# A change to a kernel

A Trainium2 kernel in raw Bass. Each change is traced through the code before it is run; then its result is given, and at the end why.

## The inputs

From the reference program:

~~~python
D_MODEL = 1024
BATCH = 1
SEQ = 512
DEPTH = 1
HEAD_DIM = 64
BLOCK_Q = 128
RMS_EPS = 1e-6
NEG_INF = -1e30
TINY = 1e-30
FOX_HEADS = 4
FORGET_BIAS_INIT = 3.0
DIL_WINDOWS = (128, 512, 2048)
DIL_RATES = (1, 4, 16)
DIL_HEADS_PER_GROUP = 2
DIL_HEADS = DIL_HEADS_PER_GROUP * len(DIL_WINDOWS)
NSA_HEADS = 6
NSA_KV_GROUPS = 2
NSA_CMP_BLOCK = 32
NSA_CMP_STRIDE = 16
NSA_CMP_HIDDEN = 256
NSA_SEL_BLOCK = 64
NSA_SEL_TOPK = 8
NSA_WINDOW = 512
FORCE_SCORE = 1e6
ALIBI_HEADS = DIL_HEADS + NSA_HEADS
D_FF = 2816
CONV_WIDTH = 3
FOX_W = FOX_HEADS * HEAD_DIM
DIL_W = DIL_HEADS * HEAD_DIM
NSA_W = NSA_HEADS * HEAD_DIM
NSA_KV_W = NSA_KV_GROUPS * HEAD_DIM
IN_SPLITS = (FOX_W, FOX_W, FOX_W, FOX_HEADS,
             DIL_W, DIL_W, DIL_W,
             NSA_W, NSA_KV_W, NSA_KV_W, NSA_KV_W, NSA_KV_W, NSA_KV_W, NSA_KV_W, NSA_HEADS * 3,
             3 * D_MODEL)
D_IN = sum(IN_SPLITS)
D_CONV = 512
CONV_GROUPS = 8
HG_HEADS = 4
HG_KD = 128
HG_VD = 128
CHUNK = 32
def setup_inputs(seed=0):
    out = dict(first_inputs(seed))
    for name, value in second_inputs(seed + 1).items():
        if name != "x":
            out[name + "_2"] = value
    return out
def setup_inputs(seed=0):
    import zlib
    import numpy as np
    out = dict(_drawn_inputs(seed))
    spreads = {}
    factors = {'norm1_g': 2.678,
     'cmp_pe': 4.601,
     'conv_gain_2': 32.67,
     'hg_lb_logits_2': 5.667,
     'hg_gain_2': 50.961,
     'norm_f_2': 21.362,
     'norm2_g': 3.677,
     'conv_b': 5.22,
     'norm_ffn_2': 18.71}
    for name, (base, spread) in spreads.items():
        noise = np.random.default_rng([zlib.crc32(name.encode()), seed]).standard_normal(out[name].shape)
        drawn = base * np.exp(spread * noise) if base else spread * noise
        out[name] = __import__('jax').numpy.asarray(drawn.astype(out[name].dtype))
    for name, factor in factors.items():
        out[name] = (out[name] * factor).astype(out[name].dtype)
    return out
~~~

## The kernel

This version passes the check below. Parts that the changes do not touch are left out, as marked.

~~~python
from contextlib import ExitStack
from math import prod
import numpy as np
import concourse.bass as bass
from concourse import mybir
ALU = mybir.AluOpType
ACT = mybir.ActivationFunctionType
F32 = mybir.dt.float32
U32 = mybir.dt.uint32
U16 = mybir.dt.uint16
AX = mybir.AxisListType.X
P = 128
S = 512
# ... lines 14 to 24 left out
ROWS_OF = (((0, 0), (0, 1), (1, 0)), ((2, 0), (3, 0), (3, 1)))
# ... lines 26 to 86 left out
                ct[:, par, i, hh, :31] = np.where(d >= 0, np.float32(-SLOPE[2 * (2 * hh + par) + 1]) * d.astype(np.float32), NEG)
                cm[:, par, i, hh, :31] = d >= 0
    c[:, CON["ctab"]:CON["ctab"] + 768] = ct.reshape(P, 768)
    c[:, CON["cmask"]:CON["cmask"] + 768] = cm.reshape(P, 768)
    c[:, CON["hmask"]:CON["hmask"] + P] = (p[:, None] // 32 == p[None, :] // 32) & (p[:, None] <= p[None, :])
    c[:, CON["smask"]:CON["smask"] + 512] = np.arange(512) % 32 != 0
    c[:, CON["blk"]:CON["blk"] + P] = (p[:, None] // 64 == p[None, :] // 64) / 64.0
    c[:, CON["all"]:CON["all"] + P] = 1 / 128.0
    return c
def weight_tiles(a):
    def cut(w, c0, n):
        return [(w.rearrange("(c p) n -> p c n", p=P)[:, :, c0:c0 + n], 8, 0, n)]
    def quarters(w, c0, n=D):
        return [([(w.rearrange("(c p) n -> p c n", p=P)[:, k:k + 4, c:c + 512], 4, 0, 512)], 512)
                for k in (0, 4) for c in range(c0, c0 + n, 512)]
    w_in, w_in2 = a["w_in"], a["w_in_2"]
    tiles = [(cut(w_in, c0, n), 256) for _, c0, n in FEAT1]
    tiles += [(cut(w_in, c0, n), 256) for c0, n, _ in TOK1]
    for w in (a["cmp_k_w1"], a["cmp_v_w1"]):
        for half in range(2):
            tiles.append(([(w.rearrange("(c p) n -> p c n", p=P)[:, half * 8:half * 8 + 8, :], 8, 0, 256)], 256))
    for j, w in enumerate((a["w_pa"], a["w_pb"], a["w_pc"])):
        tiles += [(cut(w_in, GATES + j * D + m4 * 256, 256), 256) for m4 in range(4)]
        n = PART_W[j]
        for c0 in range(0, D, n):
            tiles.append(([(w.rearrange("(c p) n -> p c n", p=P)[:, :, c0:c0 + n], BRANCH[j][1], 0, n)], n))
    tiles += quarters(a["w_o"], 0)
    for j in range(5):
        tiles += [t for c0 in (0, FF) for t in quarters(a["w_up"], c0 + j * 512, 512)]
    tiles += [(cut(a["w_up"], c0 + FF - 256, 256), 256) for c0 in (0, FF)]
    for half in range(2):
        for k0, kn in DOWN:
            tiles.append(([(a["w_down"].rearrange("(c p) n -> p c n", p=P)
                            [:, k0:k0 + kn, half * 512:half * 512 + 512], kn, 0, 512)], 512))
    tiles += [(cut(w_in2, c0, 256), 256) for c0 in (2048, 2304, 1536, 1792)]
    tiles += quarters(w_in2, 2560, 512)
    tiles += [(cut(w_in2, c0, 256), 256) for c0 in (3072, 3328)]
    for j in range(2):
        tiles += [(cut(w_in2, s * 512 + j * 256, 256), 256) for s in (0, 1, 2)]
    tiles += quarters(a["w_out_2"], 0)
    tiles += [(cut(a["peer_wq_2"], c * 256, 256), 256) for c in range(8)]
    return tiles
def heads_of():
    heads = []
    for h in range(4):
        heads.append(("fox", h, (h // 2, h % 2), h // 2, h * 64, h * 64, (0, None)))
    for h in range(6):
        heads.append(("dil", h, (2 + h // 2, h % 2), 2 + h // 2, 256 + h * 64, 256 + h * 64,
                      (1 + h // 2, SLOPE[2 * h])))
    for h in range(6):
        heads.append(("sel", h, (5 + h // 2, h % 2), 5 + h // 3, 640 + (h // 3) * 64, 640 + h * 64,
                      (0, SLOPE[2 * h + 1])))
    for h in range(6):
        heads.append(("win", h, (5 + h // 2, h % 2), 7 + h // 3, 768 + (h // 3) * 64, 640 + h * 64,
                      (0, SLOPE[2 * h + 1])))
    return heads
HEADS = heads_of()
ALPHA = 24
BESIDE = {}
for _u, _p in ([(u, ("gate", 0, m)) for m, u in enumerate((0, 1, 2, 4, 6, 8, 11, 15))]
               + [(13, ("turned", 0, 0))] + [(21 + m // 2, ("part", 0, m)) for m in range(8)]
               + [(23 + m, ("gate", 1, m)) for m in range(8)] + [(27, ("turned", 1, 0))]
               + [(31 + m // 3, ("part", 1, m)) for m in range(8)]
               + [(u, ("gate", 2, m)) for m, u in enumerate((34, 35, 36, 38, 39, 41, 43, 45))]):
    BESIDE.setdefault(_u, []).append(_p)
MIXER = [("keys", 0), ("cc", 0), ("keys", 1), ("ch", 0), ("rows", 0), ("cb", 0), ("osq", 0), ("keys", 2), ("sq", 0),
         ("sq", 1), ("on", 0), ("cc", 1), ("cn", 0), ("cn", 1), ("rows", 1), ("ch", 1), ("osq", 1), ("keys", 3),
         ("cb", 1), ("on", 1), ("rows", 2), ("osq", 2), ("sq", 2), ("sq", 3), ("rows", 3), ("cn", 2), ("cn", 3),
         ("on", 2), ("osq", 3), ("on", 3)]
UNITS = [(n, hd, il) for n, hd in enumerate(HEADS) for il in range(GB)]
HEAD = {"best": 5.0, "pairs": 3.3, "numbers": 4.4}
FEW = 4
KEEP = 16 * FEW + (16 - FEW) * FEW
LEAD = []
KEPT = 16
def expert_steps(g):
    t0 = GB * g
    head = [[(part, t, h, HEAD[part]) for h in range(0, 8, 2) for part in HEAD] + [("picked", t, 0, 0.3), ("gates", t, 0, 0.7)]
            for t in (t0, t0 + 1)]
    jobs = [[("job", t, which * P + k, 1.8) for k in range(P)] for t, which in ROWS_OF[g]]
# ... lines 167 to 186 stand in the diff
            steps.append(job)
            if later and n % 10 == 0:
                steps.append(later.pop(0))
    else:
# ... lines 191 to 199 stand in the diff
            if n % 4 == 1:
                steps.append(jobs[1].pop(0))
        for n, job in enumerate(jobs[1]):
            steps.append(job)
            if later and (n < 3 or n > 5 and n % 8 == 2):
                steps.append(later.pop(0))
        steps += jobs[2] + [("out", t, 0, 3.0) for t in DENSE]
        assert not spreads[0]
    assert not later
    return steps
EXPERTS = [expert_steps(g) for g in range(NG)]
class Signal:
    def __init__(self, sem, by=1):
        self.sem, self.by, self.n, self.at = sem, by, 0, {}
    def mark(self, *key):
        self.n += self.by
        self.at[key] = self.n
        return self.sem, self.by
    def __getitem__(self, key):
        return self.sem, self.at.get(key if isinstance(key, tuple) else (key,), 0)
class Rehearsal:
    def op(self, *args, **kwargs):
        return self
    matmul = transpose = activation = copy = tensor_copy = tensor_tensor = tensor_scalar = op
    tensor_reduce = tensor_tensor_reduce = scalar_tensor_tensor = tensor_tensor_scan = op
    reciprocal = memset = copy_predicated = max = max_index = match_replace = op
    dma_start = indirect_dma_start = then_inc = wait_ge = op
class Waits:
    def __init__(self, e, real):
        self.e, self.real, self.past = e, real, {}
    def wait_ge(self, sem, value):
        if self.real:
            assert value > 0, sem
            if self.past.get(id(sem), 0) < value:
                self.past[id(sem)] = value
                self.e.wait_ge(sem, value)
def build(nc, a):
    ctx = ExitStack()
    with ctx:
        signals = []
        def signal(name, by=1):
            s = Signal(ctx.enter_context(nc.semaphore(name)), by)
            signals.append(s)
            return s
        banks = [ctx.enter_context(nc.psum_tensor(f"bank{i}", [P, 512], F32)) for i in range(8)]
        top = [0]
        def buf(name, *shape, at=None, dt=F32):
            n = prod(shape)
            words = n if dt == F32 else n // 2
            if at is None:
                at = top[0]
                top[0] += (words + 7) // 8 * 8
            assert at % 8 == 0 and at + words <= WORDS, (name, at, words)
            v = nc.alloc_sbuf_tensor_at(name, [P, n], dt, offset=ORIGIN + 4 * at)[:, :]
            if len(shape) == 2:
                v = v.rearrange("p (a b) -> p a b", a=shape[0])
            elif len(shape) == 3:
                v = v.rearrange("p (a b c) -> p a b c", a=shape[0], b=shape[1])
            elif len(shape) == 4:
                v = v.rearrange("p (a b c d) -> p a b c d", a=shape[0], b=shape[1], c=shape[2])
            return v
        X = buf("X", GB, D)
        ht_at = top[0]
        HT = buf("HT", 8, T)
        COLS = buf("COLS", NCOL)
        FIX = buf("FIX", 258)
        IDENT, IOTA, EPS, LESS = FIX[:, 0:128], FIX[:, 128:256], FIX[:, 256:257], FIX[:, 257:258]
        SS = buf("SS", 32)
        ring_at = top[0]
        ring = [buf(f"W{i}", 2048) for i in range(RING)]
        xs_at = top[0]
        XS = [buf(f"XS{i}", D) for i in range(2)]
        kf_at = top[0]
        KF = buf("KF", 11, S)
        vt_at = top[0]
        VT = buf("VT", NT, 914)
        SEL = buf("SEL", 4, P)
        FC = buf("FC", S)
        HID = buf("HID", 2, 2, 62)
        KCT = buf("KCT", 62)
# ... lines 280 to 404 left out
        p_top, d_exp, a_exp = signal("pe_top"), signal("dve_expert"), signal("act_expert")
# ... lines 406 to 429 left out
        def number(t, i):
            return ROWS_OF[t // GB].index((t, i // P)) * P + i % P
# ... lines 432 to 464 left out
        def tensor(e, real):
# ... lines 466 to 472 left out
            def side():
                steps = EXPERTS[state["side"]]
                cost = steps[state["at"]][3]
                state["at"] += 1
                if state["at"] == len(steps):
                    state["side"] = None
                return cost
            def settle(step, *key):
                if state["side"] is not None:
                    at = EXPERTS[state["side"]].index(step)
# ... lines 483 to 694 left out
            def beside(g, what, j, m):
# ... lines 696 to 703 left out
                elif what == "turned":
                    for t in range(GB):
# ... lines 706 to 708 left out
                        elif j == 1:
# ... lines 710 to 805 left out
            def mixer(g):
# ... lines 807 to 883 left out
                for what, n in MIXER:
                    if what == "keys":
                        keys(n)
                    elif what == "rows":
                        outputs(n)
                    elif what == "on":
                        normed(n)
                    elif what == "cn":
                        conv_norm(n)
                    elif what == "cc":
                        pair("cc", n, a_mix)
                    elif what in ("ch", "cb"):
# ... lines 896 to 898 left out
            def queries(g):
                norm(g, "gf2")
                ht_ready(g, "gf2")
                for c8 in range(9):
                    if g and c8 == 0:
                        state["until"] = len(EXPERTS[g - 1])
                    elif g and c8 == 3:
# ... lines 906 to 958 left out
            for g in range(NG):
# ... lines 960 to 967 left out
                if g + 1 < NG:
                    state["side"], state["at"], state["spent"] = g, LEAD[g], 0.0
                    state["until"] = EXPERTS[g].index(("job", GB * g, 2 * P - 1, 1.8))
            spread()
        def vector(e, real):
            w = Waits(e, real)
            state = {"side": None, "at": 0}
            def catch_up(*key):
                to = paced[key]
                if state["side"] is not None:
                    steps = EXPERTS[state["side"]]
                    while state["at"] < (len(steps) if to is None else to):
                        expert(state["side"], steps[state["at"]])
                        state["at"] += 1
                    if state["at"] == len(steps):
# ... lines 983 to 990 left out
            def norm(g, name):
# ... lines 992 to 1007 left out
                if name == "gf2":
                    for t in range(GB):
# ... lines 1010 to 1012 left out
                        elif g:
# ... lines 1014 to 1268 left out
            def mixer(g):
# ... lines 1270 to 1390 left out
                for what, n in MIXER:
                    if what == "keys":
                        keys(n)
                    elif what == "ch":
                        values(2 * n)
                        values(2 * n + 1)
                    elif what == "cb":
                        gated(2 * n)
                        gated(2 * n + 1)
                    elif what == "cn":
                        conv_norm(n)
                    elif what == "on":
                        normed(n)
                add_rows(g, "mix")
            def queries(g):
# ... lines 1406 to 1410 left out
                for step in EXPERTS[g][:LEAD[g]]:
                    if step[0] == "best":
                        catch_up("top", g, step[2] + 1)
                    elif g and step[0] == "job":
# ... lines 1415 to 1445 left out
                                    T16[:, j, 1, 0:FEW].unsqueeze(1).to_broadcast([P, 16 - FEW, FEW]),
                                    ALU.add).then_inc(*d_exp.mark("pair", t, h, j))
                w.wait_ge(*d_exp["top", t, h, "i2", 3])
                e.tensor_copy(IF, I16.rearrange("p l s a -> p (l s) a"))
                w.wait_ge(*d_exp["pair", t, h, 1])
                top_sixteen(("best", t, h), [(CSC[:, h + j, :], CIX[:, h + j, :], PAIR[j][:, 0:KEEP]) for j in range(2)])
            def numbers(g, t, h):
                w.wait_ge(*d_exp["best", t, h, "i2", 1])
                e.tensor_scalar(HLI[:, :, 0, :], CIX[:, h:h + 2, :], 4, None, ALU.logical_shift_right)
                e.tensor_scalar(HLI[:, :, 1, :], CIX[:, h:h + 2, :], 2, None, ALU.logical_shift_right).then_inc(
                    *d_exp.mark("hli", t, h))
                hl = HL.rearrange("p (l s j) -> p l s j", l=2, s=2)
                first, second = hl[:, :, 0, :], hl[:, :, 1, :]
                w.wait_ge(*d_exp["hli", t, h])
                e.scalar_tensor_tensor(first, HLI[:, :, 1, :], 12.0, HLI[:, :, 0, :], ALU.subtract, ALU.max).then_inc(
                    *d_exp.mark("first", t, h))
                w.wait_ge(*d_exp["first", t, h])
                e.tensor_scalar(EX[:, :, 0, :], first, 12.0, 48.0, ALU.mult, ALU.min).then_inc(
                    *d_exp.mark("past", t, h))
                w.wait_ge(*d_exp["past", t, h])
                e.scalar_tensor_tensor(EX[:, :, 1, :], first, 4.0, EX[:, :, 0, :], ALU.mult, ALU.add).then_inc(
                    *d_exp.mark("row", t, h))
                w.wait_ge(*d_exp["row", t, h])
                e.tensor_tensor(second, CIX[:, h:h + 2, :], EX[:, :, 1, :], ALU.subtract).then_inc(
                    *d_exp.mark("hl", t, h))
                w.wait_ge(*d_exp["hl", t, h])
                e.tensor_tensor(OH, HL.unsqueeze(2).to_broadcast([P, 64, 16]),
                                IOTA[:, 0:16].unsqueeze(1).to_broadcast([P, 64, 16]), ALU.is_equal).then_inc(
                                    *d_exp.mark("equal", t, h))
                w.wait_ge(*d_exp["equal", t, h])
                one_hot = OH.rearrange("p (l j) a -> p l j a", l=4)
                e.tensor_tensor(one_hot, one_hot, IF.unsqueeze(2).to_broadcast([P, 4, 16, 16]), ALU.mult).then_inc(
                    *d_exp.mark("pick", t, h))
                w.wait_ge(*d_exp["pick", t, h])
                e.tensor_reduce(EX.rearrange("p l s j -> p (l s j)"), OH, AX, ALU.add).then_inc(
                    *d_exp.mark("add", t, h))
                w.wait_ge(*d_exp["add", t, h])
                e.scalar_tensor_tensor(IX, EX[:, :, 0, :], 128.0, EX[:, :, 1, :], ALU.mult, ALU.add).then_inc(
                    *d_exp.mark("ex", t, h))
                w.wait_ge(*d_exp["ex", t, h])
                if g:
                    last = t - GB, (0 if t - GB in DENSE else P) + 16 * h + 31
                    w.wait_ge(*slot_in[slot_of(g - 1, number(*last))][("job",) + last])
                e.tensor_copy(EI[t % 2][:, 16 * h:16 * h + 32], IX.rearrange("p l j -> p (l j)")).then_inc(
                    *d_exp.mark("index", t, h))
            def spread(t, q):
                weighted = t == DENSE[1]
                if scalar_right(t, q) and not weighted:
                    return
                w.wait_ge(*a_wts["turned", t])
                if ones_before(t, q) is not None:
                    w.wait_ge(*p_wts[ones_before(t, q)])
                left, right = LEFT[ones_of(t, q)], RIGHT[ones_of(t, q)]
                if weighted:
                    for i in range(4):
                        n = 4 * q + i
                        k = e.tensor_scalar(left[:, i, :], IOTA, TURNED[t][:, 1, n:n + 1],
                                            TURNED[t][:, 0, n:n + 1], ALU.is_equal, ALU.mult)
                if not scalar_right(t, q):
                    k = e.tensor_tensor(right, IOTA.unsqueeze(1).to_broadcast([P, 4, P]),
                                        TURNED[t][:, 2, 4 * q:4 * q + 4].unsqueeze(2).to_broadcast([P, 4, P]),
                                        ALU.is_equal)
                k.then_inc(*d_wts.mark("ones", t, q))
            def out(t):
                w.wait_ge(*a_exp["ms", t])
                e.reciprocal(SS[:, 14:15], SS[:, 13:14]).then_inc(*d_exp.mark("rs", t))
                w.wait_ge(*d_exp["rs", t])
                w.wait_ge(*nf_in["nf"])
                e.scalar_tensor_tensor(SUM[t], SUM[t], SS[:, 14:15], NF, ALU.mult, ALU.mult).then_inc(
                    *d_exp.mark("out", t))
            def expert(g, step):
                kind, t, i, _ = step
                if kind == "job":
                    job(g, t, i)
                elif kind == "best":
                    best(g, t, i)
                elif kind == "pairs":
                    pairs(t, i)
                elif kind == "numbers":
                    numbers(g, t, i)
                elif kind == "spread":
                    spread(t, i)
                elif kind == "halves":
                    e.tensor_scalar(HALF_U[t][:, 0, :], EI[t % 2], 7, None, ALU.logical_shift_right)
                    e.tensor_scalar(HALF_U[t][:, 1, :], EI[t % 2], P - 1, None, ALU.bitwise_and).then_inc(
                        *d_wts.mark("half_u", t))
                    w.wait_ge(*d_wts["half_u", t])
                    e.tensor_copy(HALF[t], HALF_U[t]).then_inc(*d_wts.mark("half", t))
                elif kind == "out":
                    for half in range(2):
                        x = SUM[t][:, half * 512:half * 512 + 512]
                        w.wait_ge(*p_wts["rows", P - 1])
                        e.tensor_tensor(x, x, ps("sum", t, half)[:, :], ALU.add).then_inc(*d_exp.mark("sum", t, half))
                    out(t)
                elif kind == "picked":
                    gw = GW[t % 2].rearrange("p (h j) -> p h j", h=8)
                    w.wait_ge(*d_exp["best", t, 6, "m2", 1])
                    if t >= GB:
                        w.wait_ge(*d_exp["aw", t - GB])
                    e.tensor_tensor(gw, CSC, CSC[:, :, 0:1].to_broadcast([P, 8, 16]), ALU.subtract).then_inc(
                        *d_exp.mark("picked", t))
                else:
                    gw = GW[t % 2].rearrange("p (h j) -> p h j", h=8)
                    w.wait_ge(*a_exp["gate", t])
                    e.tensor_reduce(GM, gw, AX, ALU.add).then_inc(*d_exp.mark("gm", t))
                    w.wait_ge(*d_exp["gm", t])
                    e.reciprocal(GM, GM).then_inc(*d_exp.mark("gr", t))
                    w.wait_ge(*d_exp["gr", t])
                    e.tensor_tensor(gw, gw, GM.unsqueeze(2).to_broadcast([P, 8, 16]), ALU.mult).then_inc(
                        *d_exp.mark("gates", t))
            def job(g, t, i):
                k, n = i % P, number(t, i)
                s = slot_of(g, n)
                x = SLOT_OF[s]
                w.wait_ge(*slot_in[s]["job", t, i])
                if i < P:
                    w.wait_ge(*d_qry["h2", g, t % GB])
                    if t == NT - 1:
                        w.wait_ge(*p_wts["turned", DENSE[0]])
                    e.tensor_tensor_reduce(out=x, in0=x, in1=NORMED[t], scale=1.0, scalar=0.0, op0=ALU.mult,
                                           op1=ALU.add, accum_out=AA[t % 2][:, k:k + 1]).then_inc(
                                               *d_exp.mark("job", t, i))
                    if k == P - 1:
                        w.wait_ge(*a_exp["gelu", t])
                        w.wait_ge(*d_exp["gates", t])
                        e.tensor_tensor(AA[t % 2], AA[t % 2], GW[t % 2], ALU.mult).then_inc(*d_exp.mark("aw", t))
                    return
                if k == 0:
                    w.wait_ge(*d_exp["aw", t])
                    if g == 0:
                        w.wait_ge(*d_qry["acc", g])
                else:
                    w.wait_ge(*d_exp["job", t, i - 1])
                e.scalar_tensor_tensor(SUM[t], x, AA[t % 2][:, k:k + 1], SUM[t], ALU.mult, ALU.add).then_inc(
                    *d_exp.mark("job", t, i))
                if k == P - 1:
                    out(t)
            e.memset(SS[:, 31:32], 1.0).then_inc(*d_set.mark("one"))
            for v in (AH, UH, STP, VCB):
                e.memset(v, 0.0)
            e.memset(ONER[0:1, :], 1.0)
            for t_small in ("cols", "fix"):
                w.wait_ge(*small_in[t_small])
            e.tensor_scalar(BQ, col("b_qa", 0, 8), 0.125, None, ALU.mult)
            e.tensor_scalar(col("b_gate", 0, 24), col("b_gate", 0, 24), 0.5, None, ALU.mult)
            e.tensor_copy(SEL[0:4, :, :], IDENT[0:4, 0:4].unsqueeze(2).to_broadcast([4, 4, P])).then_inc(
                *d_set.mark("sel"))
            w.wait_ge(*d_set["sel"])
            for g in range(NG):
                project(g)
                attend(g)
                merge(g)
                mlp(g)
                mixer(g)
                if g:
                    catch_up("queries", g)
                queries(g)
                if g + 1 < NG:
                    state["side"], state["at"] = g, LEAD[g]
                else:
                    while state["side"] is not None:
                        expert(state["side"], EXPERTS[state["side"]][state["at"]])
                        state["at"] += 1
                        if state["at"] == len(EXPERTS[state["side"]]):
                            state["side"] = None
                    for step in EXPERTS[g][LEAD[g]:]:
                        expert(g, step)
        def scalar(e, real):
# ... lines 1614 to 1617 left out
            def catch_up(*key):
                to = paced[key]
                if state["side"] is not None:
                    steps = EXPERTS[state["side"]]
                    while state["at"] < (len(steps) if to is None else to):
                        expert(state["side"], steps[state["at"]])
                        state["at"] += 1
                    if state["at"] == len(steps):
# ... lines 1626 to 1662 left out
            def project(g):
# ... lines 1664 to 1672 left out
                for name, c0, n in FEAT1:
                    for j in range((n + P - 1) // P):
# ... lines 1675 to 1682 left out
                        elif name in ("ksl", "kwn"):
# ... lines 1684 to 1689 left out
                        elif name[0] == "q":
# ... lines 1691 to 1828 left out
            def beside(g, what, j, m):
                c0, cn = BRANCH[j]
                if what == "gate":
# ... lines 1832 to 1835 left out
                    elif g and m < 4:
                        w.wait_ge(*d_cmp["fb", g, 1])
                    elif g:
# ... lines 1839 to 1841 left out
                elif what == "turned":
# ... lines 1843 to 1876 left out
            def mixer(g):
# ... lines 1878 to 1920 left out
                for what, n in MIXER:
                    if what == "keys":
                        turn_keys(n)
                    elif what == "cc":
# ... lines 1925 to 1928 left out
                    elif what == "sq":
                        w.wait_ge(*d_mix["cb", g, n])
                        square(TQ[g][n], TY[g][n], "cq", g, n)
                    elif what == "cn":
                        root(TC[g][n], "cn", n)
                    elif what == "osq":
                        w.wait_ge(*p_mix["o", g, n])
                        square(OQ[g][n], ps("o", g, n)[:, 0:T], "oq", g, n)
                    elif what == "on":
# ... lines 1938 to 2018 left out
            def expert(g, step):
# ... lines 2020 to 2024 left out
                elif kind == "job" and i == P - 1:
                    w.wait_ge(*d_exp["job", t, i])
                    e.activation(AA[t % 2], AA[t % 2], ACT.Gelu).then_inc(*a_exp.mark("gelu", t))
                elif kind == "job" and i == 2 * P - 1:
                    w.wait_ge(*d_exp["job", t, i])
                    out(t)
                elif kind == "spread":
                    spread(t, i)
                elif kind == "out":
# ... lines 2034 to 2060 left out
        def gpsimd(e, real):
            w = Waits(e, real)
            for g in range(NG):
                for n in range(JOBS):
# ... lines 2065 to 2068 left out
                    elif g:
# ... lines 2070 to 2073 left out
                    elif n == 0:
# ... lines 2075 to 2078 left out
                    w.wait_ge(*d_exp["index", t, k // 32 * 2])
# ... lines 2080 to 2148 left out
~~~

## The check

Each version is built for the chip and then run in the instruction-level simulator with its race detector on. The run must end, and the outputs must be finite and agree with the reference within bounds. A version can fail by a data race, a semaphore race, a deadlock, NaN or inf, wrong values, a read of memory that it has not written, or a refusal by the build. The simulator fills memory that was never written with NaN and refuses most reads of bytes that still belong to an earlier tile.

## Change 1, to the kernel above

~~~diff
--- before.py
+++ after.py
@@ -167,20 +167,21 @@
     spreads = [[("spread", t, q, 1.0) for q in range(P // 4)] for t in DENSE]
     steps = []
     for h in range(0, 8, 2):
-        for n in (4, 5, 5):
+        for n in (10, 11, 11) if g and h > 2 else (4, 5, 5):
             steps.append(head[0].pop(0))
             if h:
                 steps += [jobs[0].pop(0) for _ in range(n)]
+                if g and h > 2:
+                    steps += [spreads[0].pop(0) for _ in range(3)]
         if h == 2:
             LEAD.append(len(steps))
             if g:
                 steps.append(("halves", DENSE[0], 0, 1.0))
                 steps += [spreads[0].pop(0) for _ in range(2)]
-        elif g and h > 2:
-            steps += [spreads[0].pop(0) for _ in range(6)]
     steps.append(head[0].pop(0))
-    steps += [jobs[0].pop(0) for _ in range(40 if g else 6)]
-    steps += head[0]
+    if g == 0:
+        steps += [jobs[0].pop(0) for _ in range(6)]
+        steps += head[0]
     later = head[1]
     if g == 0:
         for n, job in enumerate(jobs[0] + jobs[1] + jobs[2]):
@@ -191,9 +192,11 @@
         steps.append(("halves", DENSE[1], 0, 1.0))
         for n, job in enumerate(jobs[0]):
             steps.append(job)
-            if n % 2 and spreads[0]:
+            if n % 3 == 1 and spreads[0]:
                 steps.append(spreads[0].pop(0))
-            if n in (22, 26, 30):
+            if n == P - 80:
+                steps += head[0]
+            if n in (6, 20, 34):
                 steps.append(later.pop(0))
         for n, step in enumerate(spreads[1]):
             steps.append(step)
~~~

### Trace

1. Hunks in order.
 - First loop: for `g` nonzero and `h > 2`, the job counts between head steps go from (4, 5, 5) to (10, 11, 11). Three dense spreads follow each batch. This touches the order of gathers, AA[0], and LEFT/RIGHT.
 - The block of six spreads after h = 4 and h = 6 is removed.
 - After the `picked` pop, the 40 jobs and `steps += head[0]` (the `gates` step) no longer run for g = 1. g = 0 keeps its six jobs and `gates`.
 - Second hunk: spreads go out at `n % 3 == 1`, `gates` goes in at n == P - 80, and the three later head steps move to n = 6, 20, 34. This touches GW, GM, EI, HALF_U and d_exp.

2. Is g = 0 altered? `(10, 11, 11) if g and h > 2 else (4, 5, 5)` gives 4, 5, 5, and the `if g == 0` block appends the same six jobs and `gates`. `LEAD.append(len(steps))` runs at h == 2, before any altered count, so both LEAD values stand. The g = 0 list is identical, and so is all pacing against it.

3. Job counts for g = 1. ROWS_OF[1] is (2,0), (3,0), (3,1), so jobs[0] is t = 2, k = 0..127. h = 2 takes 14 jobs (0..13). h = 4 takes 32 (14..45). h = 6 takes 32 (46..77). 50 remain, so n runs 0..49. `P - 80` is 48, which occurs, so `gates` is appended after job 126 and before job 127.

4. Does job 127 find its gates? It issues `w.wait_ge(*d_exp["gates", t])`. The mark comes one step earlier on the same queue, so the value is nonzero and reachable. Gelu on the scalar engine waits only on `d_exp["job", t, i]`, which is marked before the wait on gelu. No cycle appears there.

5. Spread counts. 32 exist for the first dense tile: 2 after h = 2, then 9 and 9, making 20. The remaining 12 go at n = 1, 4, ..., 34. `assert not spreads[0]` holds. The second tile's spreads are untouched.

6. Later steps. head[1] has 12 head parts plus `picked` and `gates`, 14 in all. Three go at n = 6, 20, 34, leaving 11. The following loop over the 120 remaining jobs[1] pops at n = 0, 1, 2 and at 10, 18, and so on, 14 or more chances. `assert not later` holds. jobs[1] first appears in the spreads[1] loop, after `numbers` for (3, 0) at n = 34, so its index exists.

7. Can a job now precede the index that its gather needs? gpsimd waits `d_exp["index", t, k // 32 * 2]`. Job 32 falls among 24..34 and needs h = 2, already issued. Job 64 falls among 56..66 in the h = 6 round and needs index h = 4, issued in the previous round. Job 96 comes after h = 6. No deadlock from this hunk.

8. Do steps for t = 3 now disturb t = 2's pending `gates`? At n = 6 `best` of t = 3 precedes `gates` of t = 2. `gates` reads `gw` = GW[0] and GM. CSC was read by `picked`, which is before the loop. `picked` of t = 3 uses GW[1]. The value flow closes on GW[t % 2].

9. What used to separate the last `numbers` from `("halves", DENSE[1])`? ROWS_OF omits (1,1) and (2,1), so DENSE is taken as tiles 1 and 2, and this halves step has t = 2. It reads `EI[t % 2]` = EI[0]:
 `e.tensor_scalar(HALF_U[t][:, 0, :], EI[t % 2], 7, None, ALU.logical_shift_right)`, with no wait in front.
 The last writer is `numbers(2, 6)`: `e.tensor_copy(EI[t % 2][:, 16 * h:16 * h + 32], ...)`, which writes columns 96..127 and marks ("index", 2, 6).
 Old order: numbers, 6 spreads, picked, 40 jobs, gates, halves. `gates` contains `w.wait_ge(*d_exp["gm", t])` and `w.wait_ge(*d_exp["gr", t])`, marks later than index on the same counter. Those waits covered the write.
 New order: numbers, jobs 67..77, three spreads, picked, halves. `gates` is now 49 jobs later.

10. Does any wait in the new stretch cover ("index", 2, 6)?
 - `numbers` itself last waits on ("ex", 2, 6), one mark short of index.
 - Jobs with i < P wait `slot_in[s]["job", t, i]` and `d_qry["h2", ...]`. The gathers of 67..77 wait on index h = 4 only. They could cover it only if a slot is reused within ten jobs, so that gather 77 waits on job 67.
 - `picked` waits `d_exp["best", t, 6, "m2", 1]` and `d_exp["aw", t - GB]`, both earlier marks.
 - `spread` waits `a_wts["turned", t]` and `p_wts[ones_before(t, q)]`. With q = 17, 18, 19, an indirect cover needs a LEFT/RIGHT ring so short that q = 19 waits for the matmuls of 17. The ring depth, `scalar_right` and the slot count are in lines left out.
 No printed line waits on d_exp at or above the index mark.

11. Does queue order suffice? The Trainium skill's VectorE page says the drain does not make a same-engine read after write safe and that a semaphore removes the staleness. It adds that one intervening Vector op also removed it in measurement, so stale values on silicon are unlikely with eleven jobs between. That is a timing observation, not an ordering. The kernel orders such pairs by semaphore, as with `w.wait_ge(*d_wts["half_u", t])` just after, and the race detector judges by ordering. The pair is therefore exposed.

12. The other halves step, t = 1, reads EI[1] written in the g = 0 sequence, with many d_exp waits since. Its place after h == 2 is unchanged. `numbers` of t = 3 overwrites EI[1] much later. Closed.

13. Weighing. Counts, asserts, indices and semaphore reachability all close. No operand, shape or allocation changes. What remains is the read of EI[0][:, 96:128] by halves of tile 2 after its write by `numbers(2, 6)`, whose only printed cover, the waits inside `gates`, has moved behind it. A short hidden ring or slot pool could cover it by chance. The forecast is a data race report on EI[0].

Verdict before the run: it fails with a data race (chance of passing: 38 in 100).

### Result

The version failed with a data race.

~~~text
RaceCondition: Single-core race (core 0)
READ(EI0_84) without proper synchronization with prior op WRITE(EI0_84) which is DVE instruction #2424, but this READ is only synchronized with DVE instructions through #2423.
Prior Instruction I-9981 : DVE TensorCopy wait:S[dve_expert]>=966 out=[dt.uint32@EI0_84_set+96:[[128, 128], [1, 32]]] in=[dt.float32@IX_213_set:[[32, 128], [1, 32]]]  update:S[dve_expert]++1
Current Instruction I-10005 : DVE TensorScalarPtr out=[dt.uint32@HALF_U2_221_set:[[256, 128], [1, 128]]] in=[dt.uint32@EI0_84_set:[[128, 128], [1, 128]], 7] op0=AluOpType.logical_shift_right reverse0=False op1=AluOpType.bypass reverse1=False apply_transpose=False is_tensor_scalar_addr=False is_scalar_tensor_tensor=False is_tensor_tensor_scan=False negate_second_output=False 
~~~

## Trying a fix

Step 9 found this fault. DVE write #2424, waiting for `dve_expert` 966, is the `tensor_copy` of `numbers(2, 6)` into `EI0_84` from column 96; I-10005 is the first `HALF_U` shift, synchronized through #2423 only. The halves step itself must wait for its tile's last index mark.

~~~diff
--- before.py
+++ after.py
@@ -1530,4 +1530,5 @@
                     spread(t, i)
                 elif kind == "halves":
+                    w.wait_ge(*d_exp["index", t, 6])
                     e.tensor_scalar(HALF_U[t][:, 0, :], EI[t % 2], 7, None, ALU.logical_shift_right)
                     e.tensor_scalar(HALF_U[t][:, 1, :], EI[t % 2], P - 1, None, ALU.bitwise_and).then_inc(
~~~

The mark `("index", t, 6)` comes after the three earlier index marks on the same counter, so one wait covers all 128 columns for both shifts. It is set earlier on the same queue, so it cannot deadlock; for tile 1 it is long past. The job and spread schedule stays as changed. The remaining risk is a second fault hidden behind the race, such as another pair once covered by the waits of `gates`, or pacing in left-out lines. Chance of passing: 85 in 100.

The patched version passed the check.

The run confirms the cause: one added wait closes the race and shows no second fault, though the patched version was not run on a chip. It cures the fault with only the missing edge and gives up no part of the change.

## Why change 1 failed

The deciding rule is the checker's, seen in the message: queue order on DVE does not order a read after a write; a semaphore wait or an explicit drain must. Before the change the waits of `gates` on `gm` and `gr` covered the write, and so did waits among the 40 jobs in front of it; the change moved `gates` behind the halves step of tile 2 and most of those 40 jobs in front of the write, and no wait left between the write and that step covers the write.

On a chip the harm is improbable. The VectorE page of the Trainium skill calls such a pair unsafe when consecutive, but measured that one intervening DVE op removes the staleness, and at least 11 job instructions intervene. That is a measurement, not an ordering guarantee, and this version was not run on a chip.

The trace in hindsight. The forecast was right. Steps 9 and 10 decided it, and the pass of the patched version bears them out.

Step 9 is false in one detail. "Old order: numbers, 6 spreads, picked, 40 jobs" omits the five jobs of the (4, 5, 5) batch: the old order was numbers, 5 jobs, 6 spreads, picked, 40 jobs, gates. The finding does not depend on it.

Step 10 left open, on left-out lines, a cover through slot reuse or a short LEFT/RIGHT ring. The message rules out both. It also confirms step 9's inference that the second dense tile is tile 2.

To carry over. When a schedule list is reordered, find, for each operand that a step does not itself wait for, which neighbour's waits covered it, and check that those waits, or others that cover it, still stand between the write and the step.
